# A change to a kernel

A Trainium2 kernel in Tile for eight cores. Each change is traced through the code before it is run; then its result is given, and at the end why.

## The inputs

From the reference program:

~~~python
D_MODEL = 1024
BATCH = 1
SEQ = 1024
DEPTH = 1
DEC_BATCH = 1
DEC_SEQ = 256
PAST_LEN = 128
GRID_W = 64
GDN_HEADS = 4
GDN_DK = 128
GDN_DV = 128
CONV_K = 5
CHUNK = 64
ATT_HEADS = 4
ATT_KV_HEADS = 2
ATT_HD = 128
ATT_GROUP = ATT_HEADS // ATT_KV_HEADS
Q_BLOCK = 128
ROPE_THETA = 10000.0
D_FF = 4 * D_MODEL
EPS = 1e-6
GDN_QK = GDN_HEADS * GDN_DK
GDN_VW = GDN_HEADS * GDN_DV
GDN_CONV_W = 2 * GDN_QK + GDN_VW
ATT_Q = ATT_HEADS * ATT_HD
ATT_KV = ATT_KV_HEADS * ATT_HD
MIX_WIDTH = GDN_VW + ATT_Q
IN_SIZES = (GDN_CONV_W, GDN_VW, GDN_HEADS, GDN_HEADS, GDN_HEADS, GDN_HEADS, ATT_Q, ATT_KV, ATT_KV)
IN_WIDTH = sum(IN_SIZES)
kernel_name = "hybrid_bidir_gdn_axial_gqa_encoder"
_drawn_inputs = setup_float32
def setup_float32(seed: int = 0) -> dict:
    key = jax.random.key(0)
    ks = jax.random.split(key, 20)
    f32 = jnp.float32
    def gain(k, shape):
        return 1.0 + 0.1 * jax.random.normal(k, shape, f32)
    dt = jnp.exp(jax.random.uniform(ks[6], (DEPTH, 2, GDN_HEADS), f32, math.log(0.001), math.log(0.1)))
    dt_bias = dt + jnp.log(-jnp.expm1(-dt))
    A_log = jnp.log(jax.random.uniform(ks[7], (DEPTH, 2, GDN_HEADS), f32, 1.0, 16.0))
    return {
        "x_prompt": jax.random.normal(ks[0], (BATCH, SEQ, D_MODEL), f32),
        "x_sample": jax.random.normal(ks[1], (DEC_BATCH, DEC_SEQ, D_MODEL), f32),
        "norm_mix_pre": gain(ks[2], (DEPTH, D_MODEL)),
        "w_in": jax.random.normal(ks[3], (DEPTH, D_MODEL, IN_WIDTH), f32) * D_MODEL ** -0.5,
        "conv_w": jax.random.normal(ks[4], (DEPTH, CONV_K, GDN_CONV_W), f32) * CONV_K ** -0.5,
        "A_log_f": A_log[:, 0],
        "A_log_b": A_log[:, 1],
        "dt_bias_f": dt_bias[:, 0],
        "dt_bias_b": dt_bias[:, 1],
        "gdn_norm_w": gain(ks[8], (DEPTH, GDN_DV)),
        "q_norm_w": gain(ks[9], (DEPTH, ATT_HD)),
        "k_norm_w": gain(ks[10], (DEPTH, ATT_HD)),
        "w_out": jax.random.normal(ks[11], (DEPTH, MIX_WIDTH, D_MODEL), f32) * MIX_WIDTH ** -0.5,
        "norm_mix_post": gain(ks[12], (DEPTH, D_MODEL)),
        "norm_mlp_pre": gain(ks[13], (DEPTH, D_MODEL)),
        "w_up": jax.random.normal(ks[14], (DEPTH, D_MODEL, D_FF), f32) * D_MODEL ** -0.5,
        "w_down": jax.random.normal(ks[15], (DEPTH, D_FF, D_MODEL), f32) * D_FF ** -0.5,
        "norm_mlp_post": gain(ks[16], (DEPTH, D_MODEL)),
    }
def setup_float32(seed=0):
    import zlib
    import numpy as np
    out = dict(_drawn_inputs(seed))
    spreads = {}
    factors = {'q_norm_w': 3.855, 'k_norm_w': 3.766}
    for name, (base, spread) in spreads.items():
        noise = np.random.default_rng([zlib.crc32(name.encode()), seed]).standard_normal(out[name].shape)
        drawn = base * np.exp(spread * noise) if base else spread * noise
        out[name] = __import__('jax').numpy.asarray(drawn.astype(out[name].dtype))
    for name, factor in factors.items():
        out[name] = (out[name] * factor).astype(out[name].dtype)
    return out
def setup_inputs():
    return {k: jnp.asarray(v).astype(jnp.bfloat16) for k, v in setup_float32(0).items()}
~~~

## The kernel

This version passes the check below. Parts that the changes do not touch are left out, as marked.

~~~python
import numpy as np
import ml_dtypes
from contextlib import ExitStack
from concourse import mybir, bass
import concourse.tile as tile
from concourse.libnrt import PhysicalAddress, get_dma_mask_from_physical, logical_to_physical_core_id
BF = mybir.dt.bfloat16
F32 = mybir.dt.float32
U16 = mybir.dt.uint16
AF = mybir.ActivationFunctionType
ALU = mybir.AluOpType
AX = mybir.AxisListType
EPS = 1e-6
DBG = None
def input_shard_spec():
    return {}
def peer_of(arm, r):
    tgt = arm.logical - arm.logical % 8 + r
    phys = logical_to_physical_core_id(tgt, arm.node_id_4)
    pa = PhysicalAddress.from_phys(phys, node_id=arm.node_id_4)
    return dict(pid=pa.pnc, routing_id=pa.rid, dma_engine_mask=get_dma_mask_from_physical(arm.pa.phys, phys))
def incs_from(arm, r):
    src = logical_to_physical_core_id(arm.logical - arm.logical % 8 + r, arm.node_id_4)
    return bin(get_dma_mask_from_physical(src, arm.pa.phys)).count("1")
# ... lines 25 to 27 left out
    ident = np.eye(128)
# ... lines 29 to 34 left out
    pd = np.zeros((2, 128, 308), np.float32)
# ... lines 36 to 47 left out
    pd = pd.astype(bf)
    msk = np.zeros((128, 2, 7, 64), np.uint16)
    for ty in range(2):
# ... lines 51 to 77 left out
class Arena:
    def __init__(self, pool, limit):
        self.pool, self.limit, self.spec = pool, limit, []
        self.off, self.made = {}, {}
    def want(self, name, shape, dtype, p0, p1):
        n = int(np.prod(shape[1:])) * (4 if dtype == F32 else 2)
        self.spec.append((name, shape, dtype, p0, p1, (n + 31) // 32 * 32))
# ... lines 85 to 98 left out
    def get(self, name):
        if name not in self.made:
            _, shape, dtype, _, _, _ = self.by[name]
            self.made[name] = self.pool.tile(list(shape), dtype, name=name, offset=self.off[name])
        return self.made[name]
def kernel(tc, ins, outs):
# ... lines 105 to 108 left out
    d_pd = nc.inline_tensor(pdn, name="t_pd")
# ... lines 110 to 112 left out
    V, S, T, G = nc.vector, nc.scalar, nc.tensor, nc.gpsimd
    SYNC = mybir.DependencyInfo(mybir.DependencyClass.Sync, mybir.DependencyReason.DATA)
    NOSYNC = mybir.DependencyInfo(mybir.DependencyClass.NoSync, mybir.DependencyReason.DATA)
    def after(a, b, info=SYNC):
        tc.add_manual_dep(a.ins, b.ins.name, info, reason="order")
    with ExitStack() as ctx:
        ctx.enter_context(nc.allow_non_contiguous_dma(reason="column slices"))
        RP = ctx.enter_context(tc.sbuf_pool(name="rot", bufs=2))
        AP_ = ctx.enter_context(tc.sbuf_pool(name="arena", bufs=1))
        PS = ctx.enter_context(tc.psum_pool(name="ps", bufs=4))
        PA = ctx.enter_context(tc.psum_pool(name="pa", bufs=2))
        PB = ctx.enter_context(tc.psum_pool(name="pb", bufs=1))
        def ps():
            return PS.tile([128, 512], F32, name="psb", tag="psb")
        def pa():
            return PA.tile([128, 512], F32, name="psa", tag="psa")
        A = Arena(AP_, 190 * 1024)
        W = A.want
# ... lines 131 to 172 left out
        W("aux", [128, 16], BF, 0, 1)
        W("wv", [47, 128], BF, 0, 0)
        W("gtmp", [128, 8, 4, 16], F32, 0, 0)
        W("sq", [128, 5, 256], BF, 1, 1)
        W("qk16", [128, 5, 2, 128], BF, 1, 2)
        W("xk", [128, 5, 128], F32, 1, 2)
        for ty in range(2):
# ... lines 180 to 190 left out
        W("oown", [128, 5, 128], F32, 3, 4)
        W("og", [128, 5, 128], BF, 4, 4)
        W("xT", [128, 8, 160], BF, 3, 4)
        for n in ("sqm", "mixw", "x1"):
            W(n, [128, 8, 160], BF, 4, 4 if n == "mixw" else 7)
        W("hm", [128, 8, 160], BF, 4, 6)
        W("act", [128, 32, 160], BF, 5, 7)
        W("x1t0", [96, 1024], BF, 5, 8)
        W("x1t1", [64, 1024], BF, 5, 8)
        W("fw", [128, 8, 160], BF, 7, 8)
        W("fin0", [96, 1024], BF, 7, 8)
        W("fin1", [64, 1024], BF, 7, 8)
        small = [("epsc", 1, 0, 8), ("sst", 6, 0, 0), ("rst", 6, 0, 0), ("gws", 32, 0, 0), ("atmp", 64, 0, 0), ("aux4", 4, 0, 2),
                 ("ssqk", 10, 1, 2), ("eb", 10, 1, 2), ("beta", 10, 1, 2), ("u", 10, 1, 2), ("na", 10, 1, 2), ("ea", 2, 1, 2),
                 ("gg", 10, 1, 2), ("sl", 10, 1, 2), ("so", 5, 3, 4), ("mhalf", 6, 0, 0), ("gates", 20, 1, 2),
                 ("r1", 160, 4, 4), ("sA", 2, 5, 8), ("r22", 2, 5, 8), ("sF0", 1, 7, 8), ("sF1", 1, 7, 8)]
        for n, w, a, b in small:
            W(n, [128, w], F32, a, b)
        for ty in range(2):
            for n, w in (("gc", 10), ("ngc", 5), ("ex", 15), ("dl", 5), ("nb", 10)):
                W(f"{n}_{ty}", [128, w], F32, 2, 3)
        A.plan()
        print("arena top", A.top)
        g_ = A.get
        pid = nc.sync.partition_id()
        hh = nc.s_assert_within(pid >> 1, 0, 3, skip_runtime_bounds_check_because="pid is below 8")
        kvh = nc.s_assert_within(pid >> 2, 0, 1, skip_runtime_bounds_check_because="pid is below 8")
        dd = pid & 1
        cat = [g_("cat0"), g_("cat1")]
        snd = [g_("snd0"), g_("snd1")]
        land, kv, X0, X1 = g_("land"), g_("kv"), g_("X0"), g_("X1")
        G0, Gp, G1, orcv = g_("G0"), g_("Gp"), g_("G1"), g_("orcv")
        x5 = [land[:, 1024 * i:1024 * i + 1024] for i in range(5)]
        hT = land[:, 5120:5120 + 5184].rearrange("p (k t) -> p k t", k=8)
        epsc = g_("epsc")
        V.memset(epsc[:], EPS)
        mhalf = g_("mhalf")
        V.memset(mhalf[:], -0.5)
        sst, rst = g_("sst"), g_("rst")
        V.memset(sst[:], 1.0)
        pl0 = S.preload_act_table_set("silu_and_others")
        with tc.collective(replica_groups=[list(range(8))],
                           shared_outs=[cat[0][:], cat[1][:], land[:], kv[:], X1[:], G1[:], orcv[:]],
                           sems=7) as cc:
            s_att, s_gdn, s_o, s_c1, s_c0, s_f0, s_f1 = cc.sems
            cb, cf, pd, msk = g_("cb"), g_("cf"), g_("pd"), g_("msk")
            ident = cb[:, 0:128]
            neg = [cb[:, 128:256], cb[:, 256:384]]
            ones_b = cb[:, 384:512]
            uu = [cf[:, 0:128], cf[:, 128:256]]
            ones_f = cf[:, 256:384]
            pdir = pd[:, 0:128]
            pdb = pd[:, 128:256]
            mskv = msk[:].bitcast(U16).rearrange("p (a l s) -> p a l s", a=2, l=7)
            sp = ins["x_prompt"][0]
            ss = ins["x_sample"][0]
            dma = nc.sync.dma_start
            wv = g_("wv")
            xh = g_("xh")
            dma(out=x5[0], in_=sp[bass.ds(dd * 896, 128), :])
            dma(out=pd[:], in_=d_pd[bass.ds(dd, 1)].squeeze(0))
            for j, n in enumerate(["norm_mix_post", "norm_mlp_pre", "norm_mlp_post", "norm_mix_pre"]):
                dma(out=wv[15 + 8 * j:23 + 8 * j, :], in_=ins[n][0].rearrange("(k p) -> k p", p=128))
            for g in range(3):
                dma(out=wv[5 * g:5 * g + 5, :], in_=ins["conv_w"][0][:, bass.ds(hh * 128 + 512 * g, 128)])
            for i in range(1, 4):
                dma(out=x5[i], in_=sp[bass.ds(dd * (896 - 256 * i) + 128 * i, 128), :])
            dma(out=x5[4], in_=ss[bass.ds(dd * 128, 128), :])
            dma(out=xh[0:2, :], in_=sp[bass.ds(512 - dd * 2, 2), :])
            dma(out=xh[2:4, :], in_=ss[bass.ds(128 - dd * 2, 2), :])
            dma(out=cb[:], in_=d_cb[:])
            wi = ins["w_in"][0].rearrange("(k p) c -> p k c", p=128)
            wg, wt, wz, wgt = g_("wg"), g_("wt"), g_("wz"), g_("wgt")
            oh, aux, rowb, rope = g_("oh"), g_("aux"), g_("rowb"), g_("rope")
            dma(out=wgt[:], in_=wi[:, :, 2048:2064])
            dma(out=oh[:], in_=d_oh[bass.ds(pid, 1), :].partition_broadcast(128))
            for j, n in enumerate(["A_log_f", "A_log_b", "dt_bias_f", "dt_bias_b"]):
                dma(out=aux[:, 4 * j:4 * j + 4], in_=ins[n][0:1, :].partition_broadcast(128))
            dma(out=wz[:, :, 0:128], in_=wi[:, :, bass.ds(hh * 128 + 1536, 128)])
            for g in range(3):
                dma(out=wg[:, :, g, :], in_=wi[:, :, bass.ds(hh * 128 + 512 * g, 128)])
            dma(out=cf[:], in_=d_cf[:])
            dma(out=wt[:, :, 0:128], in_=wi[:, :, bass.ds(hh * 128 + 2064, 128)])
            dma(out=wt[:, :, 128:256], in_=wi[:, :, bass.ds(kvh * 128 + 2576, 128)])
            dma(out=wt[:, :, 256:384], in_=wi[:, :, bass.ds(kvh * 128 + 2832, 128)])
            for j, n in enumerate(["gdn_norm_w", "q_norm_w", "k_norm_w"]):
                dma(out=rowb[:, j, :], in_=ins[n][0:1, :].partition_broadcast(128))
            dma(out=rope[:].rearrange("p a b c d -> p (a b c d)"), in_=d_rope[bass.ds(dd, 1)].squeeze(0))
            dma(out=msk[:].bitcast(U16), in_=d_msk[:])
            xa, xb = g_("xa"), g_("xb")
            dma(out=xa[:], in_=sp[bass.ds(dd * 512 + hh * 128, 128), :])
            dma(out=xb[:], in_=ss[bass.ds(dd * 128 + hh * 32, 32), :])
            wuv = ins["w_up"][0].rearrange("(k p) f -> p k f", p=128)
            wdv = ins["w_down"][0].rearrange("(k p) f -> p k f", p=128)
            wov = ins["w_out"][0].rearrange("(k p) f -> p k f", p=128)
            wu = [g_(f"wu{n}") for n in range(3)]
            for n in range(3):
                for q in range(2):
                    dma(out=wu[n][:, :, 512 * q:512 * q + 512], in_=wuv[:, :, 1024 * n + 512 * q:1024 * n + 512 * q + 512])
            wcol, diag = g_("wcol"), g_("diag")
            pw = pa()
            pwb = pw[:].bitcast(BF)
            T.transpose(pwb[:, 0:47], wv[:], pd[0:47, 260:307])
            V.tensor_copy(wcol[:], pwb[:, 0:47])
            nwb = wcol[:, 39:47].unsqueeze(2)
            for i in range(6):
                s_ = x5[i] if i < 5 else xh[:]
                n = 128 if i < 5 else 4
                junk = RP.tile([128, 1024], BF, name="junk", tag="junk", bufs=1)
                a = S.activation(junk[0:n, :], s_, AF.Square, accum_out=sst[0:n, i:i + 1])
                after(a, pl0, NOSYNC)
                G.tensor_scalar(rst[0:n, i:i + 1], sst[0:n, i:i + 1], 1.0 / 1024, EPS, op0=ALU.mult, op1=ALU.add)
                G.tensor_tensor(rst[0:n, i:i + 1], rst[0:n, i:i + 1], mhalf[0:n, i:i + 1], op=ALU.pow)
                dr = RP.tile([128, 128], BF, name="dr", tag="dr")
                if i < 5:
                    V.tensor_scalar(dr[:], pdir, rst[:, i:i + 1], None, op0=ALU.mult)
                    for hf in range(2):
                        pt = ps()
                        for k in range(4):
                            T.matmul(pt[:, 128 * k:128 * k + 128], lhsT=s_[:, 128 * (4 * hf + k):128 * (4 * hf + k) + 128], rhs=dr[:], start=True, stop=True)
                        c0 = 2 + 128 * i if i < 4 else 518
                        V.tensor_tensor(hT[:, 4 * hf:4 * hf + 4, c0:c0 + 128], pt[:].rearrange("p (k t) -> p k t", k=4),
                                        nwb[:, 4 * hf:4 * hf + 4].to_broadcast([128, 4, 128]), op=ALU.mult)
                else:
                    V.tensor_scalar(dr[0:4, 0:4], pd[0:4, 256:260], rst[0:4, i:i + 1], None, op0=ALU.mult)
                    pt = ps()
                    for k in range(8):
                        T.matmul(pt[:, 4 * k:4 * k + 4], lhsT=s_[:, 128 * k:128 * k + 128], rhs=dr[0:4, 0:4], start=True, stop=True)
                    pv = pt[:, 0:32].rearrange("p (k t) -> p k t", k=8)
                    V.tensor_tensor(hT[:, :, 514:516], pv[:, :, 0:2], nwb.to_broadcast([128, 8, 2]), op=ALU.mult)
                    V.tensor_tensor(hT[:, :, 646:648], pv[:, :, 2:4], nwb.to_broadcast([128, 8, 2]), op=ALU.mult)
            G.memset(land[:, 10304:11264], 0.0)
            G.memset(hT[:, :, 0:2], 0.0)
            G.memset(hT[:, :, 516:518], 0.0)
            gtmp, gws, atmp, aux4 = g_("gtmp"), g_("gws"), g_("atmp"), g_("aux4")
            for k in range(8):
                G.tensor_tensor(gtmp[:, k], wgt[:, k, :].unsqueeze(1).to_broadcast([128, 4, 16]), oh[:, 0], op=ALU.mult)
            V.tensor_reduce(gws[:].rearrange("p (a b) -> p a b", a=8), gtmp[:], axis=AX.X, op=ALU.add)
            V.tensor_copy(wz[:, :, 128:132], gws[:].rearrange("p (a b) -> p a b", a=8))
            at3 = atmp[:].rearrange("p (a b) -> p a b", a=4)
            G.tensor_tensor(at3, aux[:].unsqueeze(1).to_broadcast([128, 4, 16]), oh[:, 1], op=ALU.mult)
            V.tensor_reduce(aux4[:], at3, axis=AX.X, op=ALU.add)
            V.tensor_tensor(diag[:], ident.unsqueeze(1).to_broadcast([128, 15, 128]),
                            wcol[:, 0:15].unsqueeze(2).to_broadcast([128, 15, 128]), op=ALU.mult)
            zs, gates = g_("zs"), g_("gates")
            silus = []
            def base(i):
                return 2 + 128 * i if i < 4 else 518
            for i in range(5):
                pp = pa()
                for k in range(8):
                    T.matmul(pp[:, 0:132], lhsT=hT[:, k, base(i):base(i) + 128], rhs=wz[:, k, :], start=(k == 0), stop=(k == 7))
                silus.append(S.activation(zs[:, i, :], pp[:, 0:128], AF.Silu))
                V.tensor_copy(gates[:, 4 * i:4 * i + 4], pp[:, 128:132])
            pT = g_("pT")
            for half in range(2):
                for g in range(3):
                    pp = ps()
                    for k in range(8):
                        T.matmul(pp[:, 0:324], lhsT=wg[:, k, g, :], rhs=hT[:, k, 324 * half:324 * half + 324],
                                 start=(k == 0), stop=(k == 7))
                    S.copy(pT[:, g, 324 * half:324 * half + 324], pp[:, 0:324])
            for i in range(5):
                b_ = 128 * i if i < 4 else 516
                pc = ps()
                for g in range(3):
                    for j in range(5):
                        T.matmul(pc[:, 128 * g:128 * g + 128], lhsT=pT[:, g, b_ + j:b_ + j + 128],
                                 rhs=diag[:, 5 * g + j, :], start=(j == 0), stop=(j == 4))
                silus.append(S.activation(X0[:, i, :], pc[:, 0:384], AF.Silu))
            pl1 = S.preload_act_table_set("natural_log_exp_and_others")
            for s_ in silus:
                after(pl1, s_, NOSYNC)
                after(s_, pl0, NOSYNC)
            def act(out, in_, func, **kw):
                a = S.activation(out, in_, func, **kw)
                after(a, pl1, NOSYNC)
                return a
            def rsqrt_act(out, in_, scale):
                act(out, in_, AF.Ln, bias=epsc[0:in_.shape[0], :], scale=scale)
                act(out, out, AF.Exp, scale=-0.5)
            gv = gates[:].rearrange("p (i d c) -> p i d c", i=5, d=2)
            def v52(n):
                return g_(n)[:].rearrange("p (i d) -> p i d", i=5)
# ... lines 375 to 408 left out
            UW, KE, MT, QK, QP = {}, {}, {}, {}, {}
            XS, GS = [X0, X1], [G0, G1]
            EX, QD, VKs = {}, {}, {}
            def gdn_pre(ty):
                X, Gt = XS[ty], GS[ty]
                n = f"_{ty}"
                pg = ps()
                T.matmul(pg[:, 0:5], lhsT=uu[ty], rhs=Gt[:, 1, :], start=True, stop=True)
                T.matmul(pg[:, 5:10], lhsT=ones_f, rhs=Gt[:, 1, :], start=True, stop=True)
                gc, ngc, dl = g_("gc" + n), g_("ngc" + n), g_("dl" + n)
                ex = g_("ex" + n)[:].rearrange("p (a b) -> p a b", a=3)
                nb = g_("nb" + n)[:].rearrange("p (a b) -> p a b", a=2)
                first = V.tensor_copy(gc[:], pg[:, 0:10])
                V.tensor_scalar(ngc[:], gc[:, 0:5], -1.0, None, op0=ALU.mult)
                V.tensor_tensor(dl[:], gc[:, 5:10], gc[:, 0:5], op=ALU.subtract)
                act(g_("ex" + n)[:, 0:10], gc[:], AF.Exp)
                act(ex[:, 2, :], dl[:], AF.Exp)
                V.tensor_scalar(nb[:, 0, :], Gt[:, 0, :], -1.0, None, op0=ALU.mult)
                V.tensor_tensor(nb[:, 1, :], nb[:, 0, :], ex[:, 0, :], op=ALU.mult)
                VK, KB, ke, qd, AQ = g_("VK" + n), g_("KB" + n), g_("ke" + n), g_("qd" + n), g_("AQ" + n)
                q_, k_, v_ = X[:, :, 0:128], X[:, :, 128:256], X[:, :, 256:384]
                def bc(a):
                    return a.unsqueeze(2).to_broadcast([128, 5, 128])
                for c in range(5):
                    V.tensor_scalar(KB[:, c, :], k_[:, c], nb[:, 0, c:c + 1], None, op0=ALU.mult)
                    pe = ps()
                    T.matmul(pe[:, 0:128], lhsT=Gt[:, 1, c:c + 1].to_broadcast([128, 128]), rhs=uu[ty], start=True, stop=False)
                    T.matmul(pe[:, 0:128], lhsT=ident, rhs=neg[ty], start=False, stop=True)
                    ET = RP.tile([128, 128], BF, name="ET", tag="ET", bufs=3)
                    act(ET[:], pe[:, 0:128], AF.Exp, bias=ngc[:, c:c + 1])
                    pt = ps()
                    ptb = pt[:].bitcast(BF)
                    T.transpose(ptb[:, 0:128], k_[:, c], ident)
                    T.transpose(ptb[:, 128:256], KB[:, c, :], ident)
                    T.transpose(ptb[:, 256:384], q_[:, c], ident)
                    TT = RP.tile([128, 384], BF, name="TT", tag="TT", bufs=3)
                    if c % 2:
                        S.copy(TT[:], ptb[:, 0:384])
                    else:
                        V.tensor_copy(TT[:], ptb[:, 0:384])
                    pq = ps()
                    T.matmul(pq[:, 0:256], lhsT=TT[:, 0:128], rhs=TT[:, 128:384], start=True, stop=True)
                    V.tensor_tensor(AQ[:, c], pq[:, 0:256].rearrange("p (a b) -> p a b", a=2),
                                    ET[:].unsqueeze(1).to_broadcast([128, 2, 128]), op=ALU.mult)
                EX[ty], QD[ty], VKs[ty], KE[ty], QK[ty] = ex, qd, VK, ke, AQ
                return first
            def gdn_scale(ty):
                X, Gt = XS[ty], GS[ty]
                nb = g_(f"nb_{ty}")[:].rearrange("p (a b) -> p a b", a=2)
                ex = EX[ty]
                q_, k_, v_ = X[:, :, 0:128], X[:, :, 128:256], X[:, :, 256:384]
                def bc(a):
                    return a.unsqueeze(2).to_broadcast([128, 5, 128])
                V.tensor_tensor(VKs[ty][:, :, 0:128], v_, bc(Gt[:, 0, :]), op=ALU.mult)
                V.tensor_tensor(VKs[ty][:, :, 128:256], k_, bc(nb[:, 1, :]), op=ALU.mult)
                G.tensor_tensor(KE[ty][:], k_, bc(ex[:, 2, :]), op=ALU.mult)
                G.tensor_tensor(QD[ty][:], q_, bc(ex[:, 0, :]), op=ALU.mult)
            def inv_level(ty, l):
                s = 1 << l
                e, lt = ty, 1 - ty
                AQ, Xi, Ti, M = QK[ty], g_(f"Xi_{ty}"), g_(f"M0_{ty}"), g_(f"M{l}_{ty}")
                def cols(ap, w):
                    return ap.rearrange("p (n two s) -> p n two s", two=2, s=s)[:, :, w, :]
                def colsc(t, w):
                    return t[:].rearrange("p c (n two s) -> p (c n) two s", two=2, s=s)[:, :, w, :]
                pm = ps()
                for c in range(5):
                    s_ = ident if l == 0 else Ti[:, c, :]
                    T.matmul(pm[:, 64 * c:64 * c + 64], lhsT=AQ[:, c, 0, :], rhs=cols(s_, e), start=True, stop=True)
                for c0, c1 in ((0, 3), (3, 5)):
                    for c in range(c0, c1):
                        V.copy_predicated(cols(M[:, c, :], e), mskv[:, ty, l, :].rearrange("p (n s) -> p n s", s=s),
                                          pm[:, 64 * c:64 * c + 64].rearrange("p (n s) -> p n s", s=s))
                px = ps()
                for c in range(5):
                    T.matmul(px[:, 64 * c:64 * c + 64], lhsT=M[:, c, :], rhs=cols(Xi[:, c, :], lt), start=True, stop=True)
                if 0 < l < 6:
                    pq = ps()
                    for c in range(5):
                        T.matmul(pq[:, 64 * c:64 * c + 64], lhsT=Xi[:, c, :], rhs=cols(M[:, c, :], e), start=True, stop=True)
                    S.copy(colsc(Ti, e), pq[:, 0:320].rearrange("p (n s) -> p n s", s=s))
                S.copy(colsc(Xi, lt), px[:, 0:320].rearrange("p (n s) -> p n s", s=s))
            def gdn_post(ty):
                n = f"_{ty}"
                uw, mt, qp, Xi = g_("uw" + n), g_("mt" + n), g_("qp" + n), g_("Xi" + n)
                AQ, ke, qd, ex = QK[ty], KE[ty], QD[ty], EX[ty]
                for c in (range(5) if ty == 0 else (3, 2, 1, 4, 0)):
                    pu = ps()
                    T.matmul(pu[:, 0:256], lhsT=Xi[:, c, :], rhs=VKs[ty][:, c, :], start=True, stop=True)
                    S.copy(uw[:, c, :], pu[:, 0:256])
                    pz = ps()
                    T.matmul(pz[:, 0:128], lhsT=qd[:, c, :], rhs=ident, start=True, stop=False)
                    T.matmul(pz[:, 0:128], lhsT=uw[:, c, 128:256], rhs=AQ[:, c, 1, :], start=False, stop=True)
                    T.matmul(pz[:, 128:256], lhsT=uw[:, c, 128:256], rhs=ke[:, c, :], start=True, stop=True)
                    S.copy(qp[:, c, :], pz[:, 0:128])
                    V.scalar_tensor_tensor(mt[:, c, :], ident, ex[:, 1, c:c + 1], pz[:, 128:256], op0=ALU.mult, op1=ALU.add)
                UW[ty], MT[ty], QP[ty] = uw, mt, qp
            oown, osnd = g_("oown"), g_("osnd")
            def scan(seq, first):
                S_prev = None
                for ty, c in seq:
                    S_new = None
                    if (ty, c) != seq[-1]:
                        pn = ps()
                        T.matmul(pn[:, 0:128], lhsT=KE[ty][:, c, :], rhs=UW[ty][:, c, 0:128], start=True, stop=S_prev is None)
                        if S_prev is not None:
                            T.matmul(pn[:, 0:128], lhsT=MT[ty][:, c, :], rhs=S_prev[:], start=False, stop=True)
                        S_new = RP.tile([128, 128], BF, name=f"S{first}", tag=f"S{first}", bufs=3)
                        V.tensor_copy(S_new[:], pn[:, 0:128])
                    po = ps()
                    T.matmul(po[:, 0:128], lhsT=QK[ty][:, c, 1, :], rhs=UW[ty][:, c, 0:128], start=True, stop=S_prev is None)
                    if S_prev is not None:
                        T.matmul(po[:, 0:128], lhsT=QP[ty][:, c, :], rhs=S_prev[:], start=False, stop=True)
                    S.copy((oown if ty == 0 else osnd)[:, c, :], po[:, 0:128])
                    S_prev = S_new
            gdn_pre(0)
            ctab, stab = g_("ctab"), g_("stab")
            for qk in range(2):
                w4 = rowb[:, 1 + qk, :].rearrange("p (a j f) -> p a j f", a=2, j=2)
                for j in range(2):
                    V.tensor_tensor(ctab[:, :, qk, :, j, :], rope[:, :, 0], w4[:, :, j, :].unsqueeze(1).to_broadcast([128, 5, 2, 32]), op=ALU.mult)
                    V.tensor_tensor(stab[:, :, qk, :, j, :], rope[:, :, 1], w4[:, :, 1 - j, :].unsqueeze(1).to_broadcast([128, 5, 2, 32]), op=ALU.mult)
            ssqk, qk16, xk, rstq, qT = g_("ssqk"), g_("qk16"), g_("xk"), g_("rstq"), g_("qT")
            for i in range(5):
                pp = pa()
                for k in range(8):
                    T.matmul(pp[:, 0:384], lhsT=hT[:, k, base(i):base(i) + 128], rhs=wt[:, k, :], start=(k == 0), stop=(k == 7))
                S.copy(kv[:, 0, 1, 128 * i:128 * i + 128], pp[:, 256:384])
                for qk in range(2):
                    junk = RP.tile([128, 128], BF, name="junks", tag="junks")
                    S.activation(junk[:], pp[:, 128 * qk:128 * qk + 128], AF.Square, accum_out=ssqk[:, 2 * i + qk:2 * i + qk + 1])
                t1 = RP.tile([128, 2, 2, 2, 32], F32, name="t1", tag="t1")
                t2 = RP.tile([128, 2, 2, 2, 32], F32, name="t2", tag="t2")
# ... lines 542 to 548 left out
                for qk in range(2):
                    o4 = (qk16[:, i, 0, :] if qk == 0 else xk[:, i, :]).rearrange("p (a j f) -> p a j f", a=2, j=2)
                    G.tensor_tensor(o4[:, :, 0, :], t1[:, qk, :, 0, :], t2[:, qk, :, 0, :], op=ALU.subtract)
                    G.tensor_tensor(o4[:, :, 1, :], t1[:, qk, :, 1, :], t2[:, qk, :, 1, :], op=ALU.add)
            rsqrt_act(rstq[:].rearrange("p a b -> p (a b)"), ssqk[:], 1.0 / 128)
            for i in range(5):
                V.tensor_scalar(qk16[:, i, 1, :], xk[:, i, :], rstq[:, i, 1:2], None, op0=ALU.mult)
                pt = pa()
                ptb = pt[:].bitcast(BF)
                T.transpose(ptb[:, 0:128], qk16[:, i, 0, :], ident)
                T.transpose(ptb[:, 128:256], qk16[:, i, 1, :], ident)
                S.copy(qT[:, i, :], ptb[:, 0:128])
                V.tensor_copy(kv[:, 0, 0, 128 * i:128 * i + 128], ptb[:, 128:256])
            V.tensor_scalar(rstq[:], rstq[:], 128.0 ** -0.5, None, op0=ALU.mult)
            for arm in tc.SwitchCoreId([mybir.EngineType.Pool]):
                me = arm.logical % 8
                cc.remote_dma(kv[:, 1], kv[:, 0], remote_sem=s_att, **peer_of(arm, me ^ 1))
                cc.wait_inc(s_att, incs_from(arm, me ^ 1), acquire=[kv[:, 1]])
            got = gdn_pre(1)
            gdn_scale(0)
            gdn_scale(1)
            wo, wd0 = g_("wo"), g_("wd0")
            for q in range(2):
                after(dma(out=wo[:, 4 * q:4 * q + 4], in_=wov[:, 4 * q:4 * q + 4]), got)
            for q in range(2):
                after(dma(out=wd0[:, 4 * q:4 * q + 4], in_=wdv[:, 4 * q:4 * q + 4]), got)
            for l in range(7):
                inv_level(0, l)
                inv_level(1, l)
            gdn_post(0)
            gdn_post(1)
            scan([(0, 0), (0, 1), (0, 2), (0, 3), (1, 3), (1, 2), (1, 1), (1, 0)], 0)
            scan([(0, 4), (1, 4)], 1)
            def attend(i):
                pb = PB.tile([128, 1024], F32, name="pb", tag="pb")
                if i < 4:
                    nk = 8
                    T.matmul(pb[:, 0:512], lhsT=qT[:, i, :], rhs=kv[:, 0, 0, 0:512], start=True, stop=True)
                    T.matmul(pb[:, 512:1024], lhsT=qT[:, i, :], rhs=kv[:, 1, 0, 0:512], start=True, stop=True)
                    vs = [kv[:, a, 1, 128 * t:128 * t + 128] for a in range(2) for t in range(4)]
                else:
                    nk = 2
                    T.matmul(pb[:, 0:128], lhsT=qT[:, i, :], rhs=kv[:, 0, 0, 512:640], start=True, stop=True)
                    T.matmul(pb[:, 128:256], lhsT=qT[:, i, :], rhs=kv[:, 1, 0, 512:640], start=True, stop=True)
                    vs = [kv[:, a, 1, 512:640] for a in range(2)]
                nn = nk * 128
                mx = RP.tile([128, 1], F32, name="mx", tag="mx")
                V.tensor_reduce(mx[:], pb[:, 0:nn], axis=AX.X, op=ALU.max)
                V.scalar_tensor_tensor(mx[:], mx[:], -1.0, rstq[:, i, 0:1], op0=ALU.mult, op1=ALU.mult)
                pr = RP.tile([128, 1024], BF, name="pr", tag="pr", bufs=1)
                sm = RP.tile([128, 1], F32, name="sm", tag="sm")
                act(pr[:, 0:nn], pb[:, 0:nn], AF.Exp, bias=mx[:], scale=rstq[:, i, 0:1], accum_out=sm[:])
                pt = pa()
                ptb = pt[:].bitcast(BF)
                for k in range(nk):
                    T.transpose(ptb[:, 128 * k:128 * k + 128], pr[:, 128 * k:128 * k + 128], ident)
                prT = RP.tile([128, 1024], BF, name="prT", tag="prT", bufs=1)
                V.tensor_copy(prT[:, 0:nn], ptb[:, 0:nn])
# ... lines 607 to 610 left out
                oo = RP.tile([128, 128], BF, name="oo", tag="oo")
                V.tensor_scalar(oo[:], po[:, 0:128], sm[:], None, op0=ALU.mult)
                pf = pa()
                pfb = pf[:].bitcast(BF)
# ... lines 615 to 619 left out
            def slot(t, d):
                return 3 - t if d else t
            def cat_exchange(kind, sem):
                for arm in tc.SwitchCoreId([mybir.EngineType.Pool]):
                    me = arm.logical % 8
                    d, h = me & 1, me >> 1
                    tot = 0
                    for k in range(1, 4):
                        t = (h + k) % 4
                        cc.remote_dma(cat[kind][:, h, :], snd[kind][:, slot(t, d), :], remote_sem=sem, **peer_of(arm, 2 * t + d))
                        tot += incs_from(arm, 2 * t + d)
                    G.tensor_copy(cat[kind][:, h, :], snd[kind][:, slot(h, d), :])
                    cc.wait_inc(sem, tot, acquire=[cat[kind][:]])
            for i in range(5):
                attend(i)
            V.tensor_tensor(zs[:], zs[:], rowb[:, 0, :].unsqueeze(1).to_broadcast([128, 5, 128]), op=ALU.mult)
            xT = g_("xT")
            pt = pa()
            ptb = pt[:].bitcast(BF)
            for k in range(8):
                T.transpose(ptb[:, 128 * k:128 * k + 128], xa[:, 128 * k:128 * k + 128], ident)
            V.tensor_copy(xT[:, :, 0:128], ptb.rearrange("p (k t) -> p k t", k=8))
            pt = pa()
            ptb = pt[:].bitcast(BF)
            for k in range(8):
                T.transpose(ptb[:, 32 * k:32 * k + 32], xb[:, 128 * k:128 * k + 128], ident[0:32, 0:32])
            V.tensor_copy(xT[:, :, 128:160], ptb[:, 0:256].rearrange("p (k t) -> p k t", k=8))
            cat_exchange(1, s_c1)
            for arm in tc.SwitchCoreId([mybir.EngineType.Pool]):
                me = arm.logical % 8
                cc.remote_dma(orcv[:], osnd[:], remote_sem=s_o, **peer_of(arm, me ^ 1))
                cc.wait_inc(s_o, incs_from(arm, me ^ 1), acquire=[orcv[:]])
            so, og = g_("so"), g_("og")
            V.tensor_tensor(oown[:], oown[:], orcv[:], op=ALU.add)
            for i in range(5):
                jk = RP.tile([128, 128], BF, name="junks", tag="junks")
                S.activation(jk[:], oown[:, i, :], AF.Square, accum_out=so[:, i:i + 1])
            rsqrt_act(so[:], so[:], 1.0 / 128)
            pt = pa()
            ptb = pt[:].bitcast(BF)
            for i in range(5):
                V.scalar_tensor_tensor(og[:, i, :], oown[:, i, :], so[:, i:i + 1], zs[:, i, :], op0=ALU.mult, op1=ALU.mult)
                T.transpose(ptb[:, 128 * i:128 * i + 128], og[:, i, :], pdir if i < 4 else pdb)
            V.tensor_copy(snd[0][:, :, 0:128], ptb[:, 0:512].rearrange("p (a b) -> p a b", a=4))
            V.tensor_copy(snd[0][:, :, 128:160], ptb[:, 512:640].rearrange("p (a b) -> p a b", a=4))
            cat_exchange(0, s_c0)
            groups = [(0, 3), (3, 3), (6, 2)]
            sqm, mixw, x1, hm, r1 = g_("sqm"), g_("mixw"), g_("x1"), g_("hm"), g_("r1")
            banks = [ps() for _ in groups]
            for kind in (1, 0):
                for gi, (m0, nm) in enumerate(groups):
                    for m in range(nm):
                        for k in range(4):
                            T.matmul(banks[gi][:, 160 * m:160 * m + 160], lhsT=wo[:, 4 * kind + k, 128 * (m0 + m):128 * (m0 + m) + 128],
                                     rhs=cat[kind][:, k, :], start=(kind == 1 and k == 0 and m == 0), stop=(kind == 0 and k == 3),
                                     skip_group_check=True)
            pr = pa()
            for gi, (m0, nm) in enumerate(groups):
                s_ = banks[gi][:, 0:160 * nm].rearrange("p (m t) -> p m t", m=nm)
                last = act(sqm[:, m0:m0 + nm, :], s_, AF.Square)
                V.tensor_tensor(mixw[:, m0:m0 + nm, :], s_, wcol[:, 15 + m0:15 + m0 + nm].unsqueeze(2).to_broadcast([128, nm, 160]), op=ALU.mult)
                for m in range(m0, m0 + nm):
                    T.matmul(pr[:, 0:160], lhsT=ones_b, rhs=sqm[:, m, :], start=(m == 0), stop=(m == 7))
            wu.append(g_("wu3"))
            wd = [wd0, g_("wd1"), g_("wd2"), g_("wd3")]
            for q in range(2):
                after(dma(out=wu[3][:, :, 512 * q:512 * q + 512], in_=wuv[:, :, 3072 + 512 * q:3584 + 512 * q]), last)
            for n in (1, 2):
                for q in range(2):
# ... lines 689 to 714 left out
            TB = [(0, 96), (96, 64)]
# ... lines 716 to 740 left out
            for b, (t0, nt) in enumerate(TB):
# ... lines 742 to 745 left out
                for m0, nm in mg:
                    pp = ps()
                    for m in range(nm):
                        for k in range(32):
                            T.matmul(pp[:, nt * m:nt * m + nt], lhsT=wd[k // 8][:, k % 8, 128 * (m0 + m):128 * (m0 + m) + 128],
                                     rhs=actv[:, k, t0:t0 + nt], start=(k == 0), stop=(k == 31))
                    s_ = pp[:, 0:nt * nm].rearrange("p (m t) -> p m t", m=nm)
                    act(sqm[:, m0:m0 + nm, t0:t0 + nt], s_, AF.Square)
                    V.tensor_tensor(fw[:, m0:m0 + nm, t0:t0 + nt], s_, wcol[:, 31 + m0:31 + m0 + nm].unsqueeze(2).to_broadcast([128, nm, nt]), op=ALU.mult)
                    for m in range(m0, m0 + nm):
                        T.matmul(pss[0:nt, 0:1], lhsT=sqm[:, m, t0:t0 + nt], rhs=ones_b[:, 0:1], start=(m == 0), stop=(m == 7))
                        T.transpose(ptb[0:nt, 128 * m:128 * m + 128], fw[:, m, t0:t0 + nt], ident)
                f1 = sF[b][0:nt, :]
                r_ = r22[0:nt, b:b + 1]
                V.scalar_tensor_tensor(f1, pss[0:nt, 0:1], r_, r_, op0=ALU.mult, op1=ALU.mult)
                rsqrt_act(f1, f1, 1.0 / 1024)
                V.tensor_tensor(f1, f1, r_, op=ALU.mult)
                V.scalar_tensor_tensor(fin[b][:], ptb[0:nt, :], f1, x1t[b][:], op0=ALU.mult, op1=ALU.add)
                for arm in tc.SwitchCoreId([mybir.EngineType.Pool]):
                    me = arm.logical % 8
                    sem = (s_f0, s_f1)[b]
                    if me == 0:
                        cc.wait_inc(sem, sum(incs_from(arm, s) for s in range(1, 8)), acquire=[land[:]])
                    else:
                        if b == 0:
                            dst = land[0:96, 1024 * me - 1024:1024 * me]
                        else:
                            dst = land[64 * (me % 2):64 * (me % 2) + 64, 7168 + 1024 * (me // 2):8192 + 1024 * (me // 2)]
                        cc.remote_dma(dst, fin[b][:], remote_sem=sem, **peer_of(arm, 0))
                for s in range(8):
                    d, h = s & 1, s >> 1
                    ba, bb = 128 * (h + 4 * d), 128 * d + 32 * h
                    if b == 0:
                        srct = fin[0][:] if s == 0 else land[0:96, 1024 * s - 1024:1024 * s]
                        (nc.sync if s % 2 else nc.scalar).dma_start(out=outs[0][0, ba:ba + 96, :], in_=srct)
                    else:
                        p0, c0 = 64 * (s % 2), 7168 + 1024 * (s // 2)
                        srct = (lambda a, z: fin[1][a:z, :]) if s == 0 else (lambda a, z: land[p0 + a:p0 + z, c0:c0 + 1024])
                        nc.sync.dma_start(out=outs[0][0, ba + 96:ba + 128, :], in_=srct(0, 32))
                        nc.scalar.dma_start(out=outs[1][0, bb:bb + 32, :], in_=srct(32, 64))
~~~

## The check

Each version is built for the chip and then run in the instruction-level simulator with its race detector on. The run must end, and the outputs must be finite and agree with the reference within bounds. A version can fail by a data race, a semaphore race, a deadlock, NaN or inf, wrong values, a read of memory that it has not written, or a refusal by the build. The simulator fills memory that was never written with NaN and refuses most reads of bytes that still belong to an earlier tile. Tile gives a tile its slot at its first write; tiles of one tag take their slots in the order in which the code first writes them, while other ready work may be reordered; a deadlock over slots is found when the kernel is built.

## Change 1, to the kernel above

~~~diff
--- before.py
+++ after.py
@@ -200,7 +200,7 @@
         W("fw", [128, 8, 160], BF, 7, 8)
         W("fin0", [96, 1024], BF, 7, 8)
         W("fin1", [64, 1024], BF, 7, 8)
-        small = [("epsc", 1, 0, 8), ("sst", 6, 0, 0), ("rst", 6, 0, 0), ("gws", 32, 0, 0), ("atmp", 64, 0, 0), ("aux4", 4, 0, 2),
+        small = [("tick", 1, 2, 2), ("epsc", 1, 0, 8), ("sst", 6, 0, 0), ("rst", 6, 0, 0), ("gws", 32, 0, 0), ("atmp", 64, 0, 0), ("aux4", 4, 0, 2),
                  ("ssqk", 10, 1, 2), ("eb", 10, 1, 2), ("beta", 10, 1, 2), ("u", 10, 1, 2), ("na", 10, 1, 2), ("ea", 2, 1, 2),
                  ("gg", 10, 1, 2), ("sl", 10, 1, 2), ("so", 5, 3, 4), ("mhalf", 6, 0, 0), ("gates", 20, 1, 2),
                  ("r1", 160, 4, 4), ("sA", 2, 5, 8), ("r22", 2, 5, 8), ("sF0", 1, 7, 8), ("sF1", 1, 7, 8)]
@@ -247,17 +247,17 @@
             dma = nc.sync.dma_start
             wv = g_("wv")
             xh = g_("xh")
-            dma(out=x5[0], in_=sp[bass.ds(dd * 896, 128), :])
-            dma(out=pd[:], in_=d_pd[bass.ds(dd, 1)].squeeze(0))
-            for j, n in enumerate(["norm_mix_post", "norm_mlp_pre", "norm_mlp_post", "norm_mix_pre"]):
-                dma(out=wv[15 + 8 * j:23 + 8 * j, :], in_=ins[n][0].rearrange("(k p) -> k p", p=128))
-            for g in range(3):
-                dma(out=wv[5 * g:5 * g + 5, :], in_=ins["conv_w"][0][:, bass.ds(hh * 128 + 512 * g, 128)])
-            for i in range(1, 4):
+            for i in range(4):
                 dma(out=x5[i], in_=sp[bass.ds(dd * (896 - 256 * i) + 128 * i, 128), :])
+                if i == 0:
+                    dma(out=pd[:], in_=d_pd[bass.ds(dd, 1)].squeeze(0))
             dma(out=x5[4], in_=ss[bass.ds(dd * 128, 128), :])
             dma(out=xh[0:2, :], in_=sp[bass.ds(512 - dd * 2, 2), :])
             dma(out=xh[2:4, :], in_=ss[bass.ds(128 - dd * 2, 2), :])
+            for j, n in enumerate(["norm_mix_post", "norm_mlp_pre", "norm_mlp_post", "norm_mix_pre"]):
+                G.dma_start(out=wv[15 + 8 * j:23 + 8 * j, :], in_=ins[n][0].rearrange("(k p) -> k p", p=128))
+            for g in range(3):
+                dma(out=wv[5 * g:5 * g + 5, :], in_=ins["conv_w"][0][:, bass.ds(hh * 128 + 512 * g, 128)])
             dma(out=cb[:], in_=d_cb[:])
             wi = ins["w_in"][0].rearrange("(k p) c -> p k c", p=128)
             wg, wt, wz, wgt = g_("wg"), g_("wt"), g_("wz"), g_("wgt")
@@ -284,7 +284,7 @@
             wdv = ins["w_down"][0].rearrange("(k p) f -> p k f", p=128)
             wov = ins["w_out"][0].rearrange("(k p) f -> p k f", p=128)
             wu = [g_(f"wu{n}") for n in range(3)]
-            for n in range(3):
+            for n in range(2):
                 for q in range(2):
                     dma(out=wu[n][:, :, 512 * q:512 * q + 512], in_=wuv[:, :, 1024 * n + 512 * q:1024 * n + 512 * q + 512])
             wcol, diag = g_("wcol"), g_("diag")
@@ -297,10 +297,9 @@
                 s_ = x5[i] if i < 5 else xh[:]
                 n = 128 if i < 5 else 4
                 junk = RP.tile([128, 1024], BF, name="junk", tag="junk", bufs=1)
-                a = S.activation(junk[0:n, :], s_, AF.Square, accum_out=sst[0:n, i:i + 1])
+                a = S.activation(junk[0:n, :], s_, AF.Square, scale=1.0 / 32, accum_out=sst[0:n, i:i + 1])
                 after(a, pl0, NOSYNC)
-                G.tensor_scalar(rst[0:n, i:i + 1], sst[0:n, i:i + 1], 1.0 / 1024, EPS, op0=ALU.mult, op1=ALU.add)
-                G.tensor_tensor(rst[0:n, i:i + 1], rst[0:n, i:i + 1], mhalf[0:n, i:i + 1], op=ALU.pow)
+                G.tensor_scalar(rst[0:n, i:i + 1], sst[0:n, i:i + 1], EPS, -0.5, op0=ALU.add, op1=ALU.pow)
                 dr = RP.tile([128, 128], BF, name="dr", tag="dr")
                 if i < 5:
                     V.tensor_scalar(dr[:], pdir, rst[:, i:i + 1], None, op0=ALU.mult)
@@ -330,8 +329,8 @@
             at3 = atmp[:].rearrange("p (a b) -> p a b", a=4)
             G.tensor_tensor(at3, aux[:].unsqueeze(1).to_broadcast([128, 4, 16]), oh[:, 1], op=ALU.mult)
             V.tensor_reduce(aux4[:], at3, axis=AX.X, op=ALU.add)
-            V.tensor_tensor(diag[:], ident.unsqueeze(1).to_broadcast([128, 15, 128]),
-                            wcol[:, 0:15].unsqueeze(2).to_broadcast([128, 15, 128]), op=ALU.mult)
+            for t in range(15):
+                S.activation(diag[:, t, :], ident, AF.Copy, scale=wcol[:, t:t + 1])
             zs, gates = g_("zs"), g_("gates")
             silus = []
             def base(i):
@@ -475,18 +474,17 @@
                 for c in range(5):
                     s_ = ident if l == 0 else Ti[:, c, :]
                     T.matmul(pm[:, 64 * c:64 * c + 64], lhsT=AQ[:, c, 0, :], rhs=cols(s_, e), start=True, stop=True)
-                for c0, c1 in ((0, 3), (3, 5)):
-                    for c in range(c0, c1):
-                        V.copy_predicated(cols(M[:, c, :], e), mskv[:, ty, l, :].rearrange("p (n s) -> p n s", s=s),
-                                          pm[:, 64 * c:64 * c + 64].rearrange("p (n s) -> p n s", s=s))
-                px = ps()
-                for c in range(5):
-                    T.matmul(px[:, 64 * c:64 * c + 64], lhsT=M[:, c, :], rhs=cols(Xi[:, c, :], lt), start=True, stop=True)
+                V.copy_predicated(colsc(M, e).rearrange("p (c n) s -> p c n s", c=5),
+                                  mskv[:, ty, l, :].rearrange("p (n s) -> p n s", s=s).unsqueeze(1).to_broadcast([128, 5, 64 // s, s]),
+                                  pm[:, 0:320].rearrange("p (c n s) -> p c n s", c=5, s=s))
                 if 0 < l < 6:
                     pq = ps()
                     for c in range(5):
                         T.matmul(pq[:, 64 * c:64 * c + 64], lhsT=Xi[:, c, :], rhs=cols(M[:, c, :], e), start=True, stop=True)
                     S.copy(colsc(Ti, e), pq[:, 0:320].rearrange("p (n s) -> p n s", s=s))
+                px = ps()
+                for c in range(5):
+                    T.matmul(px[:, 64 * c:64 * c + 64], lhsT=M[:, c, :], rhs=cols(Xi[:, c, :], lt), start=True, stop=True)
                 S.copy(colsc(Xi, lt), px[:, 0:320].rearrange("p (n s) -> p n s", s=s))
             def gdn_post(ty):
                 n = f"_{ty}"
@@ -564,10 +562,13 @@
                 me = arm.logical % 8
                 cc.remote_dma(kv[:, 1], kv[:, 0], remote_sem=s_att, **peer_of(arm, me ^ 1))
                 cc.wait_inc(s_att, incs_from(arm, me ^ 1), acquire=[kv[:, 1]])
-            got = gdn_pre(1)
+            got = G.tensor_copy(g_("tick")[:], kv[:, 1, 0, 0:1])
+            gdn_pre(1)
             gdn_scale(0)
             gdn_scale(1)
             wo, wd0 = g_("wo"), g_("wd0")
+            for q in range(2):
+                after(dma(out=wu[2][:, :, 512 * q:512 * q + 512], in_=wuv[:, :, 2048 + 512 * q:2560 + 512 * q]), got)
             for q in range(2):
                 after(dma(out=wo[:, 4 * q:4 * q + 4], in_=wov[:, 4 * q:4 * q + 4]), got)
             for q in range(2):
@@ -644,11 +645,11 @@
             for k in range(8):
                 T.transpose(ptb[:, 32 * k:32 * k + 32], xb[:, 128 * k:128 * k + 128], ident[0:32, 0:32])
             V.tensor_copy(xT[:, :, 128:160], ptb[:, 0:256].rearrange("p (k t) -> p k t", k=8))
-            cat_exchange(1, s_c1)
             for arm in tc.SwitchCoreId([mybir.EngineType.Pool]):
                 me = arm.logical % 8
                 cc.remote_dma(orcv[:], osnd[:], remote_sem=s_o, **peer_of(arm, me ^ 1))
                 cc.wait_inc(s_o, incs_from(arm, me ^ 1), acquire=[orcv[:]])
+            cat_exchange(1, s_c1)
             so, og = g_("so"), g_("og")
             V.tensor_tensor(oown[:], oown[:], orcv[:], op=ALU.add)
             for i in range(5):
@@ -777,7 +778,7 @@
                     ba, bb = 128 * (h + 4 * d), 128 * d + 32 * h
                     if b == 0:
                         srct = fin[0][:] if s == 0 else land[0:96, 1024 * s - 1024:1024 * s]
-                        (nc.sync if s % 2 else nc.scalar).dma_start(out=outs[0][0, ba:ba + 96, :], in_=srct)
+                        nc.sync.dma_start(out=outs[0][0, ba:ba + 96, :], in_=srct)
                     else:
                         p0, c0 = 64 * (s % 2), 7168 + 1024 * (s // 2)
                         srct = (lambda a, z: fin[1][a:z, :]) if s == 0 else (lambda a, z: land[p0 + a:p0 + z, c0:c0 + 1024])
~~~

### Trace

1. The hunks in order:
   - `small` gains `tick`, [128,1] F32, phase 2 to 2.
   - The early loads are reordered. The four norm rows of `wv` move to `G.dma_start`.
   - The loop loading `wu` shrinks from 3 trips to 2.
   - `Square` gains `scale=1.0 / 32`, and two Pool instructions become one `tensor_scalar` with add and pow.
   - `diag` is made by 15 `S.activation` Copies instead of one Vector product.
   - In `inv_level` five predicated copies become one, and `px` moves behind `pq`.
   - `got` becomes a Pool copy of `kv[:, 1, 0, 0:1]` into `tick`. `wu[2]` is loaded after it.
   - The `orcv` exchange (s_o) moves ahead of `cat_exchange(1, s_c1)`.
   - The `b == 0` output DMAs all go to `nc.sync`.

2. `tick` space. One F32 is 4 bytes, rounded to 32 bytes per partition by `(n + 31) // 32 * 32`. `plan` is left out, so the total cannot be formed; the growth is small.

3. Early loads. Trip i=0 gives `dd * (896 - 0) + 0`, equal to the old `dd * 896`. Trips 1 to 3 keep the old formula, so x5[0..3] are all written; x5[4] and xh keep their lines. Rows of `wv`: conv writes 5g..5g+4, that is 0 to 14. The norms write 15+8j..22+8j for j=0..3, that is 15 to 46. All 47 rows that `T.transpose(pwb[:, 0:47], wv[:], ...)` reads are still written. Could a Pool-issued DMA be illegal here? It neither casts nor transposes if both sides are bf16, and the Trainium skill's DMA page lists simple copies from GpSimd as software-generated. The transpose reads the same tile, so Tile orders it behind all seven DMAs.

4. `Square` with scale. An ACTIVATE computes func(scale·in + bias), so each term is (x/32)² = x²/1024, and the accumulator holds the mean of squares over 1024 columns. `tensor_scalar(rst, sst, EPS, -0.5, add, pow)` gives (mean + EPS)^-0.5, as the two old instructions did. Both are SBUF operands on Pool, and pow already ran on Pool in the removed line. For i=5, rows 0:4 are written and 0:4 are read. `mhalf` is still memset and merely unread now. This closes.

5. `diag`. Old: diag[p,t,f] = ident[p,f]·wcol[p,t]. New: for t=0, 7 and 14, `diag[:, t, :]` = ident·scale with `scale=wcol[:, t:t+1]`, a per-partition pointer, giving the same product. All 15 slices read by `diag[:, 5 * g + j, :]` (top index 14) are written. Does Copy need a table that `pl0` or `pl1` displaces? The Trainium skill's ScalarE page says cheap functions such as copy sit in every set, so either set serves. Is the pointer's dtype legal? `wcol`'s declaration is among the left-out lines, and every printed use is a Vector tensor operand. If it is bf16, ScalarE would get a bf16 pointer scale; the Trainium skill does not say that is refused. This stays a residual doubt.

6. The fused predicated copy. `colsc(M, e)` is p (c n) s. c steps 128 and n steps 2s with 64/s entries; (64/s)·2s = 128, so the merge is uniform, and splitting by c=5 restores it.
   - l=0: s=1, n=64, shape [128,5,64,1].
   - l=3: s=8, n=8, shape [128,5,8,8].
   - l=6: s=64, n=1, shape [128,5,1,64].

   The mask view is 64 wide, regrouped (n s), and broadcast over c with step 0 to `[128, 5, 64 // s, s]`, the same shape. The PSUM read `pm[:, 0:320]` is 1280 bytes, inside one 2 KiB bank, with columns 64c + n·s + s', exactly the old slices. Three free dims per operand is what the passing `ctab` product uses. PSUM is read by one operand only. All five slices written before are written now.

7. `px` behind `pq`. `pq` reads Xi and M; its copy writes Ti columns e. `px` reads M and the old Xi; only the last copy writes Xi. For 0 < l < 6, Ti is M0 while M is M{l}, a different tile, so the Ti write does not disturb `px`. At l=0, M is M0 itself and the `pq` branch is skipped. At l=6 it is skipped too. The `psb` slots: pm, pq, px take at most three first writes per call from four, each evacuated by a copy that waits only on its own matmuls. No cycle forms.

8. `got`. `G.tensor_copy(tick, kv[:, 1, 0, 0:1])` comes after `cc.wait_inc(s_att, ..., acquire=[kv[:, 1]])`, so the half received from the peer is acquired, and the peer sent a full `kv[:, 0]`: the K columns are written by the five `V.tensor_copy(kv[:, 0, 0, ...])`. The reader and the waiter are both Pool, and the copy follows in code. bf16 to F32 in SBUF is legal on Pool. `tick` is never read, so no unwritten bytes arise. The DMAs depending on `got` are bound by a Sync edge; nothing that `got` needs depends on `wu[2]`, `wo` or `wd0`. Could the wait on a peer turn into a cycle? The data that the send of kv carries comes from the attention projections, on every core alike, and weights loaded later feed none of them.

9. `wu[2]` moved. It is written as columns 0:512 and 512:1024 from DRAM 2048 to 3071, the same source as the old n=2 trip. `wu = [g_(...) for n in range(3)]` still makes the tile, and its reads are in the MLP (partly left out), far later. Its arena region is planned from its own phases, which the diff does not edit; a later first write stays inside them. Tile's dependency on the write covers the reads.

10. Exchange order. Both blocks exist on all eight cores in the same new order. s_o has one sender, me^1; s_c1 has three senders with parity d. The semaphores stay separate, so no increments mix. `osnd` is complete once both `scan` calls have run, before `attend`; `snd[1]` still comes from `attend` (partly left out). Can the Pool wait on s_o block the peer? The peer's send of `osnd` stands ahead of its own wait, and the data it carries comes from its scans. Those need X1, G1 and local data already received. Is `orcv` exposed to an earlier landing than before? Between the kv exchange and this point nothing printed writes `orcv`; it is a shared output made before the collective, and its only reader is `oown + orcv` after the acquire. Earlier, `cat_exchange(1)` waited only on same-parity cores, never on me^1, so its removal from the front takes away no wait that protected the peer's `orcv`.

11. Output DMAs on `nc.sync`. For s=0 the source is `fin[0]`; for s=1..7 it is `land[0:96, 1024s-1024:1024s]`, up to column 7168, acquired by the s_f0 wait. Destinations are disjoint 96-row ranges, so no order among them is needed.

12. Weighing. Values, shapes and semaphore counts match the old code in each place. The riskiest new access is the Pool read of `kv[:, 1]`, closed by `acquire=[kv[:, 1]]` directly before it. What remains open is the ScalarE pointer scale from `wcol`, whose dtype is not printed; it would be a build refusal if it mattered. The forecast is a pass.

Verdict before the run: it passes the check (chance of passing: 80 in 100).

### Result

The version was refused by the build.

~~~text
AssertionError: tensor_scalar on nc.gpsimd: op0=add and op1=pow must each be one of bypass, add, subtract, mult, max, min, is_equal, is_gt, is_ge, is_le, is_lt, the Pool engine's TENSOR_SCALAR op set (neuron-cc: NCC_IXCG966 "Instruction engine check failed (Pool)"; a bit-vector op pair is a Vector-engine-only form there, NCC_IBIR766). not_equal and the bit-vector ops run on nc.vector.tensor_scalar; divide, pow, mod and abs_max on neither engine's tensor_scalar
~~~

## Trying a fix

The message names a `tensor_scalar` on `nc.gpsimd` with op0=add and op1=pow. It admits add but not pow, and says that pow is on neither engine's `tensor_scalar`. The only printed line of that form is `G.tensor_scalar(rst[0:n, i:i + 1], sst[0:n, i:i + 1], EPS, -0.5, op0=ALU.add, op1=ALU.pow)`, set by the change. Step 4 reasoned that pow already ran on Pool; it did, but as `G.tensor_tensor` with `mhalf` as its second input. A repair has to add EPS with permitted scalar ops and raise to -0.5 through the `tensor_tensor` form. `Square` already divides by 1024, so the multiplier must be 1.0, not 1.0 / 1024. Moving the line to Vector would be refused too. No other printed Pool line uses pow or a `tensor_scalar`.

~~~diff
--- before.py
+++ after.py
@@ -300,5 +300,6 @@
                 a = S.activation(junk[0:n, :], s_, AF.Square, scale=1.0 / 32, accum_out=sst[0:n, i:i + 1])
                 after(a, pl0, NOSYNC)
-                G.tensor_scalar(rst[0:n, i:i + 1], sst[0:n, i:i + 1], EPS, -0.5, op0=ALU.add, op1=ALU.pow)
+                G.tensor_scalar(rst[0:n, i:i + 1], sst[0:n, i:i + 1], 1.0, EPS, op0=ALU.mult, op1=ALU.add)
+                G.tensor_tensor(rst[0:n, i:i + 1], rst[0:n, i:i + 1], mhalf[0:n, i:i + 1], op=ALU.pow)
                 dr = RP.tile([128, 128], BF, name="dr", tag="dr")
                 if i < 5:
~~~

Both Pool instructions have the ops and operands of the version that passed; only the multiplier differs, and it matches the scaled `Square`. `mhalf` is still filled with -0.5 and its region covers phase 0. No tile or semaphore is added. The refusal came early in the build, so a later fault may be hidden: the `wcol` pointer scale of the `diag` copies, the four-dimensional predicated copy, or the space for `tick`. These keep the chance below certainty. Chance of passing: 77 in 100.

The patched version passed the check.

The run confirms the cure in the simulator; the patched version was not run on a chip. The patch gives up only the fusion of two Pool instructions, and keeps the scaled `Square`. "A repair has to" is too strong: an add of EPS alone, with no multiplier, computes the same, and the power -0.5 need not come from `tensor_tensor`, since `rsqrt_act` makes it from Ln and Exp on ScalarE. The other hunks passed together, none tested alone. The printed code shows no second place to mend.

## Why change 1 failed

What decides the case is that an instruction form has its own op set on an engine: an ALU op that one form accepts there may be refused in another. The rule comes from the build's message. Before the change these lines kept to it, since the Pool `tensor_scalar` used only mult and add, and the exponent came from a tensor. The arithmetic of the fused line was sound.

On a chip. The build refuses this version, so no program exists and nothing reaches a chip.

The trace in hindsight. Step 4 went wrong. It closed the merged line with "pow already ran on Pool in the removed line". The removed line with pow was a two-tensor instruction; the removed `G.tensor_scalar` had `op0=ALU.mult, op1=ALU.add`. The step treated legality as belonging to the engine and the ALU op, and did not check the pair of instruction and op. It even noted that `mhalf` became unread without asking why a whole tensor filled with -0.5 had been kept for the exponent, when an immediate would have been simpler. That tensor and the split into two Pool instructions were the printed hints; the op list itself appears only in the message.

Step 6 rested the three free dims on the `ctab` product, which is an ordinary `tensor_tensor`, the same kind of borrowing across instructions; there it did no harm, as the patched version keeps the merged `copy_predicated` and passes. The doubt left open in step 5, the pointer scale from `wcol`, is also in the patched version, and the build accepted it.

Step 7 says that each copy "waits only on its own matmuls". That is false: the copy into `Xi` also waits for the `pq` matmuls, which read `Xi`, and the copy into `Ti` also waits for the `pm` matmuls, which read `Ti`. Those matmuls are all issued earlier, so the step's conclusion that no cycle forms still holds.

Steps 8 and 10 also take `cc.wait_inc` for a wait that Pool executes ("The reader and the waiter are both Pool", "the Pool wait on s_o"). By default it only declares that the semaphore will gain a count and holds no engine; what orders the copy into `tick` and the reader of `orcv` is that each reads a buffer named in `acquire=`. This had no part in the refusal.

To carry over. When a change fuses two instructions into one, check each ALU op against the op set of the new instruction on that engine: `pow` accepted in a Pool `tensor_tensor` says nothing about `pow` in a `tensor_scalar`.
